# A change to a kernel

A Trainium2 kernel in Tile for eight cores. Each change is traced through the code before it is run; then its result is given, and at the end why.

## The inputs

From the reference program:

~~~python
D_MODEL = 1024
BATCH = 1
SEQ = 512
DEPTH = 1
N_ATTN_HEADS = 8
ATTN_HEAD_DIM = 64
ATTN_WIDTH = N_ATTN_HEADS * ATTN_HEAD_DIM
Q_BLOCK = 128
FORGET_BIAS_OFFSET = 3.0
N_SGU_GROUPS = 8
SGU_GROUP_DIM = 64
SGU_WIDTH = N_SGU_GROUPS * SGU_GROUP_DIM
CHUNK = 128
N_BRANCHES = 2
D_FF = 2816
RMS_EPS = 1e-6
LN_EPS = 1e-5
IN_SIZES = (ATTN_WIDTH, ATTN_WIDTH, ATTN_WIDTH, N_ATTN_HEADS, SGU_WIDTH, SGU_WIDTH, N_BRANCHES * D_MODEL)
IN_WIDTH = sum(IN_SIZES)
SPLIT_POINTS = tuple(sum(IN_SIZES[:i + 1]) for i in range(len(IN_SIZES) - 1))
kernel_name = "macaron_fox_sgu_gated_hybrid"
_drawn_inputs = setup_float32
def setup_float32(seed: int = 0) -> dict:
    key = jax.random.key(0)
    ks = jax.random.split(key, 20)
    f32 = jnp.float32
    def nrm(k, shape, scale):
        return jax.random.normal(k, shape, f32) * scale
    L = DEPTH
    return {
        "x": nrm(ks[0], (BATCH, SEQ, D_MODEL), 1.0),
        "ffn1_norm": 1.0 + nrm(ks[1], (L, D_MODEL), 0.05),
        "ffn1_w_in": nrm(ks[2], (L, D_MODEL, 2 * D_FF), D_MODEL ** -0.5),
        "ffn1_w_out": nrm(ks[3], (L, D_FF, D_MODEL), D_FF ** -0.5),
        "mix_norm": 1.0 + nrm(ks[4], (L, D_MODEL), 0.05),
        "w_in": nrm(ks[5], (L, D_MODEL, IN_WIDTH), D_MODEL ** -0.5),
        "b_forget": FORGET_BIAS_OFFSET + nrm(ks[6], (L, N_ATTN_HEADS), 0.1),
        "b_gate": nrm(ks[7], (L, N_BRANCHES * D_MODEL), 0.1),
        "sgu_ln_gain": 1.0 + nrm(ks[8], (L, SGU_WIDTH), 0.05),
        "sgu_ln_bias": nrm(ks[9], (L, SGU_WIDTH), 0.05),
        "sgu_w_spatial": nrm(ks[10], (L, N_SGU_GROUPS, CHUNK, CHUNK), CHUNK ** -0.5),
        "sgu_b_spatial": 1.0 + nrm(ks[11], (L, N_SGU_GROUPS, CHUNK), 0.1),
        "w_up_attn": nrm(ks[12], (L, ATTN_WIDTH, D_MODEL), ATTN_WIDTH ** -0.5),
        "w_up_sgu": nrm(ks[13], (L, SGU_WIDTH, D_MODEL), SGU_WIDTH ** -0.5),
        "w_out": nrm(ks[14], (L, D_MODEL, D_MODEL), D_MODEL ** -0.5),
        "ffn2_norm": 1.0 + nrm(ks[15], (L, D_MODEL), 0.05),
        "ffn2_w_in": nrm(ks[16], (L, D_MODEL, 2 * D_FF), D_MODEL ** -0.5),
        "ffn2_w_out": nrm(ks[17], (L, D_FF, D_MODEL), D_FF ** -0.5),
        "final_norm": 1.0 + nrm(ks[18], (D_MODEL,), 0.05),
    }
def setup_float32(seed=0):
    import zlib
    import numpy as np
    out = dict(_drawn_inputs(seed))
    spreads = {}
    factors = {'b_forget': 53.872,
     'b_gate': 3.461,
     'sgu_ln_gain': 5.337,
     'sgu_ln_bias': 5.196,
     'ffn2_norm': 3.132}
    for name, (base, spread) in spreads.items():
        noise = np.random.default_rng([zlib.crc32(name.encode()), seed]).standard_normal(out[name].shape)
        drawn = base * np.exp(spread * noise) if base else spread * noise
        out[name] = __import__('jax').numpy.asarray(drawn.astype(out[name].dtype))
    for name, factor in factors.items():
        out[name] = (out[name] * factor).astype(out[name].dtype)
    return out
def setup_inputs():
    return {k: jnp.asarray(v).astype(jnp.bfloat16) for k, v in setup_float32(0).items()}
~~~

## The kernel

This version passes the check below.

~~~python
from concourse import mybir
import concourse.bass as bass
from concourse.masks import make_identity
AX = ("core_a", "core_b", "hbm")
F32 = mybir.dt.float32
BF = mybir.dt.bfloat16
ACT = mybir.ActivationFunctionType
OP = mybir.AluOpType
AXX = mybir.AxisListType.X
G = [list(range(8))]
WJ = [128, 128, 96]
HID = 352
def input_shard_spec():
    return {
        "ffn1_w_out": (None, AX, None),
        "ffn2_w_out": (None, AX, None),
        "sgu_w_spatial": (None, AX, None, None),
        "sgu_b_spatial": (None, AX, None),
        "sgu_ln_gain": (None, AX),
        "sgu_ln_bias": (None, AX),
        "b_forget": (None, AX),
    }
def kernel(tc, ins, outs):
    nc = tc.nc
    out = outs[0][0]
    V, S, P, T, SP = nc.vector, nc.scalar, nc.gpsimd, nc.tensor, nc.sync
    pid = nc.sync.partition_id()
    ET = mybir.EngineType
    from contextlib import ExitStack
    with ExitStack() as es:
        cst = es.enter_context(tc.sbuf_pool(name="cst", bufs=1))
        wk = es.enter_context(tc.sbuf_pool(name="wk", bufs=2))
        ps = es.enter_context(tc.psum_pool(name="ps", bufs=8))
        es.enter_context(tc.manual_schedule(engines={ET.PE, ET.Activation, ET.DVE, ET.SP, ET.Pool}))
        def bank(dtype=F32, n=512):
            return ps.tile([128, n], dtype, name="bank", tag="bank")
        def dep(inst, name):
            tc.add_manual_dep(inst.ins, name, mybir.DependencyInfo(
                mybir.DependencyClass.Sync, mybir.DependencyReason.DATA), reason="load order")
        x = ins["x"][0]
        X0 = cst.tile([128, 8192], BF, name="X0", tag="X0")
        xr = []
        w1 = cst.tile([128, 8, 2, HID], BF, name="w1", tag="wi")
        def win_view(w):
            return w.rearrange("(k p) (two n) -> p k two n", p=128, two=2)
        w1v, w2v = win_view(ins["ffn1_w_in"][0]), win_view(ins["ffn2_w_in"][0])
        for t in range(4):
            xt = X0[:, t * 1024:(t + 1) * 1024]
            (S if t < 2 else SP).dma_start(out=xt, in_=x[t * 128:(t + 1) * 128, :])
            xr.append(xt)
            for k in ((), (0, 1), (2,), (3, 4, 5, 6, 7))[t]:
                SP.dma_start(out=w1[:, k], in_=w1v[:, k, :, bass.ds(pid * HID, HID)])
        warm = cst.tile([128, 512], BF, name="warm")
        V.memset(warm[:], 0.0)
        vec1 = cst.tile([8, 128], BF, name="vec1")
        S.dma_start(out=vec1[:], in_=ins["ffn1_norm"][0].rearrange("(k p) -> k p", p=128))
        def load_wout(nm, w):
            tt = cst.tile([128, 3, 1024], BF, name=nm, tag="wo")
            i_ = SP.dma_start(out=tt[:, 0:2, :], in_=w[0:256, :].rearrange("(j p) n -> p j n", p=128))
            SP.dma_start(out=tt[0:96, 2, :], in_=w[256:352, :])
            return tt, i_
        w1o, _ = load_wout("w1o", ins["ffn1_w_out"][0])
        xo = cst.tile([128, 4, 128], BF, name="xo")
        SP.dma_start(out=xo[:], in_=x.rearrange("(t p) n -> p t n", p=128)[:, :, bass.ds(pid * 128, 128)])
        own4 = cst.tile([4, 128], BF, name="own4")
        SP.dma_start(out=own4[0:2, :], in_=ins["b_gate"][0].rearrange("(two n) -> two n", two=2)[:, bass.ds(pid * 128, 128)])
        SP.dma_start(out=own4[2:3, :], in_=ins["mix_norm"][:, bass.ds(pid * 128, 128)])
        SP.dma_start(out=own4[3:4, :], in_=ins["ffn2_norm"][:, bass.ds(pid * 128, 128)])
        wsp = cst.tile([128, 128], BF, name="wsp")
        SP.dma_start(out=wsp[:], in_=ins["sgu_w_spatial"][0, 0])
        rows1 = cst.tile([1, 320], BF, name="rows1")
        SP.dma_start(out=rows1[:, 0:128], in_=ins["sgu_b_spatial"][0])
        SP.dma_start(out=rows1[:, 128:192], in_=ins["sgu_ln_gain"][0].unsqueeze(0))
        SP.dma_start(out=rows1[:, 192:256], in_=ins["sgu_ln_bias"][0].unsqueeze(0))
        SP.dma_start(out=rows1[:, 256:257], in_=ins["b_forget"][0].unsqueeze(0))
        win = ins["w_in"][0].rearrange("(k p) n -> p k n", p=128)
        wvf = cst.tile([128, 8, 130], BF, name="wvf")
        wqk = cst.tile([128, 8, 128], BF, name="wqk")
        wu = cst.tile([128, 8, 64], BF, name="wu")
        wga = cst.tile([128, 8, 128], BF, name="wga")
        wgs = cst.tile([128, 8, 128], BF, name="wgs")
        wup = cst.tile([128, 8, 128], BF, name="wup")
        wout = cst.tile([128, 8, 128], BF, name="wout")
        g4b = cst.tile([128, 128], BF, name="g4b")
        SP.dma_start(out=wvf[:, :, 0:64], in_=win[:, :, bass.ds(pid * 64 + 1024, 64)])
        SP.dma_start(out=wvf[:, :, 64:128], in_=win[:, :, bass.ds(pid * 64 + 2056, 64)])
        SP.dma_start(out=wvf[:, :, 128:129], in_=win[:, :, bass.ds(pid + 1536, 1)])
        SP.dma_start(out=wqk[:, :, 0:64], in_=win[:, :, bass.ds(pid * 64, 64)])
        SP.dma_start(out=wqk[:, :, 64:128], in_=win[:, :, bass.ds(pid * 64 + 512, 64)])
        SP.dma_start(out=wu[:], in_=win[:, :, bass.ds(pid * 64 + 1544, 64)])
        SP.dma_start(out=wga[:], in_=win[:, :, bass.ds(pid * 128 + 2568, 128)])
        SP.dma_start(out=wgs[:], in_=win[:, :, bass.ds(pid * 128 + 3592, 128)])
        late = []
        def late_load(f):
            late.append(f)
        def up_load(hh):
            v_ = ins[("w_up_attn", "w_up_sgu")[hh]][0].rearrange("(r p) n -> p r n", p=64)
            return SP.dma_start(out=wup[hh * 64:hh * 64 + 64], in_=v_[:, :, bass.ds(pid * 128, 128)])
        w2ov = ins["ffn2_w_out"][0]
        late_load(lambda: [up_load(0), up_load(1)])
        late_load(lambda: [SP.dma_start(out=wout[:], in_=ins["w_out"][0].rearrange("(r p) n -> p r n", p=128)[
            :, :, bass.ds(pid * 128, 128)])])
        for k in range(0, 8, 2):
            late_load(lambda k=k: [SP.dma_start(out=w2[:, k_], in_=w2v[:, k_, :, bass.ds(pid * HID, HID)])
                                   for k_ in (k, k + 1)])
        late_load(lambda: [SP.dma_start(out=w2o[:, 0:2, :], in_=w2ov[0:256, :].rearrange("(j p) n -> p j n", p=128))])
        late_load(lambda: [SP.dma_start(out=w2o[0:96, 2, :], in_=w2ov[256:352, :]),
                           SP.dma_start(out=g4b[:], in_=ins["final_norm"][bass.ds(pid * 128, 128)].partition_broadcast(128))])
        def load_after(name, n=1):
            for i in range(n):
                if late:
                    for inst in late.pop(0)():
                        dep(inst, name)
        ident = cst.tile([128, 128], BF, name="ident")
        make_identity(nc, ident[:])
        identf = cst.tile([128, 128], F32, name="identf")
        P.tensor_copy(identf[:], ident[:])
        onesf = cst.tile([128, 128], F32, name="onesf")
        P.memset(onesf[:], 1.0)
        mhalf = cst.tile([128, 4], F32, name="mhalf")
        P.memset(mhalf[:], -0.5)
        halfI = cst.tile([128, 128], BF, name="halfI")
        quarI = cst.tile([128, 128], BF, name="quarI")
        onem = cst.tile([128, 1], BF, name="onem")
        negf = cst.tile([128, 128], F32, name="negf")
        one1 = cst.tile([1, 1], F32, name="one1")
        oneb = cst.tile([1, 128], BF, name="oneb")
        onec = cst.tile([128, 1], BF, name="onec")
        eps6 = cst.tile([128, 1], F32, name="eps6")
        tri = cst.tile([128, 128], F32, name="tri")
        cmask = cst.tile([128, 128], BF, name="cmask")
        wspm = cst.tile([128, 128], BF, name="wspm")
        P.memset(one1[:], 1.0)
        def constants():
            P.tensor_scalar(halfI[:], ident[:], 0.5, None, OP.mult)
            P.tensor_scalar(quarI[:], ident[:], 0.25, None, OP.mult)
            P.memset(onem[:], 1.0 / 1024)
            P.memset(negf[:], -1.0)
            P.memset(oneb[:], 1.0)
            P.memset(onec[:], 1.0)
            P.memset(eps6[:], 1e-6)
            P.memset(tri[:], 1.0)
            P.affine_select(out=tri[:], in_=tri[:], compare_op=OP.is_ge, fill=0.0, base=0,
                            pattern=[[1, 128]], channel_multiplier=-1)
            P.memset(cmask[:], 0.0)
            P.affine_select(out=cmask[:], in_=cmask[:], compare_op=OP.is_ge, fill=1e30, base=0,
                            pattern=[[-1, 128]], channel_multiplier=1)
            P.affine_select(out=wspm[:], in_=wsp[:], compare_op=OP.is_ge, fill=0.0, base=0,
                            pattern=[[-1, 128]], channel_multiplier=1)
        junk = cst.tile([1, 8], F32, name="junk")
        def table(func):
            S.activation(junk[:, 0:1], one1[:], func)
        def new(nm, shape, dt=F32):
            return cst.tile(shape, dt, name=nm)
        H2 = range(2)
        rcv1 = [new(f"rcv1{h}", [128, 8, 256], BF) for h in H2]
        hg1a = [new(f"hg1a{h}", [128, 8, 256], BF) for h in H2]
        st1a = [new(f"st1a{h}", [128, 8, 2]) for h in H2]
        lsa = [new(f"lsa{h}", [128, 8, 4]) for h in H2]
        ra = [new(f"ra{h}", [128, 8, 256], BF) for h in H2]
        mga = [new(f"mga{h}", [128, 8, 256], BF) for h in H2]
        hg2a = [new(f"hg2a{h}", [128, 8, 256], BF) for h in H2]
        st2a = [new(f"st2a{h}", [128, 8, 2]) for h in H2]
        rcv2 = [new(f"rcv2{t}", [128, 8, 128], BF) for t in range(4)]
        fin = [new(f"fin{t}", [128, 8, 65]) for t in range(4)]
        cc = es.enter_context(tc.collective(
            replica_groups=G, sems=26,
            shared_outs=[b[:] for b in rcv1 + hg1a + st1a + lsa + mga + hg2a + st2a + rcv2 + fin]
            + [ra[h][q * 64:q * 64 + 64] for h in H2 for q in range(2)]))
        sems = list(cc.sems)
        def send(dst, y, gather):
            i0 = len(nc.cur_bb.bb.instructions)
            sem = sems.pop(0)
            if gather:
                inc = cc.remote_dma_broadcast_einops(dst, y, remote_sem=sem, repeat="R p f -> S p R f")
            else:
                inc = cc.remote_dma_broadcast_einops(dst, y, remote_sem=sem, rearrange="R p S f -> S p R f")
            cc.wait_inc(sem, inc, acquire=[dst])
            return nc.cur_bb.bb.instructions[i0].name
        table(ACT.Silu)
        pw = bank()
        for _ in range(6):
            T.matmul(pw[:], lhsT=warm[:, 0:128], rhs=warm[:], start=True, stop=True)
        xg = X0[:, 4096:8192].rearrange("p (k r) -> p k r", k=8)
        ss = cst.tile([128, 4], F32, name="ss")
        pv_ = bank(BF, 1024)
        T.transpose(pv_[:, 0:8], vec1[:], ident[0:8, 0:8])
        g1 = cst.tile([128, 8], F32, name="g1")
        V.tensor_copy(g1[:], pv_[:, 0:8])
        def sq_act(t):
            jk = wk.tile([128, 1024], BF, name="jk", tag="tg")
            S.activation(jk[:], xr[t], ACT.Square, accum_out=ss[:, t:t + 1])
        def sq_dve(t):
            jk3 = wk.tile([128, 1024], BF, name="jk3", tag="sb")
            V.tensor_tensor_reduce(jk3[:], xr[t], xr[t], 1.0, 0.0, OP.mult, OP.add, ss[:, t:t + 1])
        def turn_x0(h, pts, t):
            for k in range(8):
                o = (k % 4) * 256 + t * 128
                T.transpose(pts[k // 4][:, o:o + 128], xr[2 * h + t][:, k * 128:(k + 1) * 128], ident[:])
        def turn_x1(h, pts):
            for k in range(8):
                src = pts[k // 4][:, (k % 4) * 256:(k % 4 + 1) * 256]
                dst = xg[:, k, h * 256:(h + 1) * 256]
                if k % 2 == 0:
                    V.tensor_scalar(dst, src, g1[:, k:k + 1], None, OP.mult)
                else:
                    S.activation(dst, src, ACT.Copy, scale=g1[:, k:k + 1])
        def rows_rstd(nm, h, mean):
            rq = new(f"rq{nm}{h}", [128, 2])
            if nm == "1":
                V.tensor_scalar(rq[:], mean, 1.0 / 1024, 1e-6, OP.mult, OP.add)
            else:
                V.tensor_scalar(rq[:], mean, 1e-6, None, OP.add)
            rr = new(f"rr{nm}{h}", [128, 2])
            P.tensor_tensor(rr[:], rq[:], mhalf[:, 0:2], OP.pow)
            return rr
        def spread(nm, h, rr):
            pb = bank()
            for t in range(2):
                dg = wk.tile([128, 128], F32, name="dg", bufs=4)
                V.tensor_scalar(dg[:], identf[:], rr[:, t:t + 1], None, OP.mult)
                T.matmul(pb[:, t * 128:(t + 1) * 128], lhsT=onesf[:], rhs=dg[:], start=True, stop=True)
            rs = new(f"rs{nm}{h}", [128, 256])
            S.copy(rs[:], pb[:, 0:256])
            return rs
        def evac(nm, h, j, pg, pu, rs, tanh):
            w = WJ[j]
            t1 = wk.tile([128, 256], F32, name="t1")
            V.tensor_tensor(t1[0:w], pg[0:w], rs[0:w], OP.mult)
            s1 = wk.tile([128, 256], BF, name="s1")
            if tanh:
                S.activation(s1[0:w], t1[0:w], ACT.Tanh, scale=0.5)
            else:
                S.activation(s1[0:w], t1[0:w], ACT.Silu)
            t2 = wk.tile([128, 256], BF, name="t2")
            V.tensor_tensor(t2[0:w], pu[0:w], rs[0:w], OP.mult)
            hd = new(f"{nm}h{h}{j}", [128, 256], BF)
            if tanh:
                t3 = wk.tile([128, 256], BF, name="t3")
                V.tensor_tensor(t3[0:w], t1[0:w], t2[0:w], OP.mult)
                V.scalar_tensor_tensor(hd[0:w], s1[0:w], 1.0, t3[0:w], OP.add, OP.mult)
            else:
                V.tensor_tensor(hd[0:w], s1[0:w], t2[0:w], OP.mult)
            return hd
        def in_j(w, j, rhs):
            p = bank()
            for g in range(2):
                for k in range(8):
                    T.matmul(p[0:WJ[j], g * 256:(g + 1) * 256], lhsT=w[:, k, g, j * 128:j * 128 + WJ[j]],
                             rhs=rhs(k), start=k == 0, stop=k == 7)
            return p[:, 0:256], p[:, 256:512]
        def out1(h, hid, dst, cts):
            for c in cts:
                po = bank()
                for kk in range(2):
                    k = 2 * c + kk
                    for j in range(3):
                        w = WJ[j]
                        T.matmul(po[:, kk * 256:(kk + 1) * 256], lhsT=w1o[0:w, j, k * 128:(k + 1) * 128],
                                 rhs=hid[j][0:w, :], start=j == 0, stop=j == 2)
                src = po[:].rearrange("p (s r) -> p s r", s=2)
                if c % 2 == 0:
                    V.tensor_copy(dst[:, 2 * c:2 * c + 2, :], src)
                else:
                    S.copy(dst[:, 2 * c:2 * c + 2, :], src)
        def stat_send(h, hT, dst, nm):
            sq = wk.tile([128, 256], BF, name="sq")
            S.activation(sq[:], hT, ACT.Square)
            pst = bank()
            for t in range(2):
                T.matmul(pst[:, t:t + 1], lhsT=sq[:, t * 128:(t + 1) * 128], rhs=onem[:], start=True, stop=True)
            st = new(f"st{nm}{h}", [128, 2])
            V.tensor_copy(st[:], pst[:, 0:2])
            return send(dst, st[:], True)
        def summed(nm, h, src):
            sm = new(f"sm{nm}{h}", [128, src.shape[2]])
            V.tensor_reduce(sm[:], src.rearrange("p r f -> p f r"), AXX, OP.add)
            return sm
        nbf = cst.tile([128, 1], F32, name="nbf")
        own = cst.tile([128, 4], F32, name="own")
        hbg = cst.tile([128, 4], F32, name="hbg")
        g2, g3 = own[:, 2:3], own[:, 3:4]
        hg3 = hbg[:, 3:4]
        lngb = cst.tile([128, 64], F32, name="lngb")
        wsT = cst.tile([128, 128], BF, name="wsT")
        wsum = cst.tile([1, 128], F32, name="wsum")
        lbf = cst.tile([1, 64], F32, name="lbf")
        Bc = cst.tile([128, 128], BF, name="Bc")
        xoT = cst.tile([128, 512], F32, name="xoT")
        xog = cst.tile([128, 512], F32, name="xog")
        def prep0():
            pb = bank()
            T.matmul(pb[:, 0:4], lhsT=own4[:], rhs=ident[0:4, 0:4], start=True, stop=True)
            T.matmul(pb[:, 4:5], lhsT=oneb[:], rhs=rows1[:, 256:257], start=True, stop=True)
            T.matmul(pb[:, 64:128], lhsT=oneb[:], rhs=rows1[:, 128:192], start=True, stop=True)
            V.tensor_copy(own[:], pb[:, 0:4])
            V.tensor_scalar(nbf[:], pb[:, 4:5], -1.0, None, OP.mult)
            V.tensor_scalar(hbg[:], own[:], 0.5, None, OP.mult)
            V.tensor_copy(lngb[:], pb[:, 64:128])
            pt = bank(BF, 1024)
            for t in range(4):
                T.transpose(pt[:, t * 128:(t + 1) * 128], xo[:, t, :], ident[:])
            T.transpose(pt[:, 512:640], wspm[:], ident[:])
            S.copy(xoT[:], pt[:, 0:512])
            V.tensor_scalar(xog[:], pt[:, 0:512], g2, None, OP.mult)
            V.tensor_copy(wsT[:], pt[:, 512:640])
            V.tensor_copy(lbf[:], rows1[:, 192:256])
        def prep1():
            pws = bank()
            T.matmul(pws[0:1, 0:128], lhsT=onec[:], rhs=wsT[:], start=True, stop=True)
            V.tensor_copy(wsum[:], pws[0:1, 0:128])
        def prep2():
            pB = bank()
            T.matmul(pB[64:128, 0:128], lhsT=lbf[:], rhs=wsum[:], start=True, stop=False)
            T.matmul(pB[64:128, 0:128], lhsT=oneb[:, 0:64], rhs=rows1[:, 0:128], start=False, stop=True)
            S.copy(Bc[64:128], pB[64:128, 0:128])
        pts0 = [bank(BF, 1024) for _ in range(2)]
        turn_x0(0, pts0, 0)
        turn_x0(0, pts0, 1)
        turn_x1(0, pts0)
        sq_act(0)
        sq_dve(1)
        rr1 = [rows_rstd("1", 0, ss[:, 0:2]), None]
        constants()
        rs1 = [None, None]
        accA = [(bank(), bank()) for _ in range(3)]
        for k in range(8):
            for j in range(3):
                for g in range(2):
                    T.matmul(accA[j][g][0:WJ[j], 0:256], lhsT=w1[:, k, g, j * 128:j * 128 + WJ[j]],
                             rhs=xg[:, k, 0:256], start=k == 0, stop=k == 7)
            if k == 2:
                pts1 = [bank(BF, 1024) for _ in range(2)]
                turn_x0(1, pts1, 0)
            if k == 3:
                turn_x0(1, pts1, 1)
                turn_x1(1, pts1)
                sq_act(2)
                sq_dve(3)
            if k == 5:
                rs1[0] = spread("1", 0, rr1[0])
                rr1[1] = rows_rstd("1", 1, ss[:, 2:4])
        hid1 = [[], []]
        for j in range(3):
            hid1[0].append(evac("f1", 0, j, accA[j][0][:, 0:256], accA[j][1][:, 0:256], rs1[0], False))
        xB = lambda k: xg[:, k, 256:512]
        pB0 = in_j(w1, 0, xB)
        rs1[1] = spread("1", 1, rr1[1])
        pB1 = in_j(w1, 1, xB)
        hid1[1].append(evac("f1", 1, 0, *pB0, rs1[1], False))
        y1 = [new(f"y1{h}", [128, 8, 256], BF) for h in H2]
        out1(0, hid1[0], y1[0], range(4))
        i_ = send(rcv1[0][:], y1[0][:], False)
        load_after(i_, 2)
        hid1[1].append(evac("f1", 1, 1, *pB1, rs1[1], False))
        pB2 = in_j(w1, 2, xB)
        hid1[1].append(evac("f1", 1, 2, *pB2, rs1[1], False))
        prep0()
        prep1()
        prep2()
        st = [dict(), dict()]
        def red1(h):
            pr = bank()
            for q in range(8):
                T.matmul(pr[:, 0:256], lhsT=halfI[:], rhs=rcv1[h][:, q, :], start=q == 0, stop=q == 7)
            hg = new(f"hg1{h}", [128, 256], BF)
            V.scalar_tensor_tensor(hg[:], pr[:, 0:256], g2, xog[:, h * 256:(h + 1) * 256], OP.mult, OP.add)
            i_ = send(hg1a[h][:], hg[:], True)
            load_after(i_)
            h1 = new(f"h1{h}", [128, 256])
            V.tensor_tensor(h1[:], pr[:, 0:256], xoT[:, h * 256:(h + 1) * 256], OP.add)
            st[h]["h1"] = h1
            stat_send(h, h1[:], st1a[h][:], "1")
        kT = new("kT", [64, 512], BF)
        cbs = new("cbs", [128, 512])
        vr = new("vr", [128, 4, 64], BF)
        sp = new("sp", [128, 4])
        def proj_rows(h):
            d = st[h]
            d["prow"] = p = bank()
            for t in range(2):
                for k in range(8):
                    T.matmul(p[:, t * 256:t * 256 + 129], lhsT=hg1a[h][:, k, t * 128:(t + 1) * 128], rhs=wvf[:, k, 0:129],
                             start=k == 0, stop=k == 7)
        def proj_cols(h):
            d = st[h]
            d["pqk"] = p = bank()
            for k in range(8):
                T.matmul(p[:, 0:256], lhsT=wqk[:, k, :], rhs=hg1a[h][:, k, :], start=k == 0, stop=k == 7)
            d["pu"] = p = bank()
            for k in range(8):
                T.matmul(p[64:128, 0:256], lhsT=wu[:, k, :], rhs=hg1a[h][:, k, :], start=k == 0, stop=k == 7)
        def proj_gates(h):
            d = st[h]
            d["pg"] = p = bank()
            for gi, w in enumerate((wga, wgs)):
                for k in range(8):
                    T.matmul(p[:, gi * 256:(gi + 1) * 256], lhsT=w[:, k, :], rhs=hg1a[h][:, k, :],
                             start=k == 0, stop=k == 7)
        def rstd2(h):
            d = st[h]
            d["rr"] = rows_rstd("2", h, summed("2", h, st1a[h][:])[:])
        def mix_in(h):
            d = st[h]
            rr, p = d["rr"], d["prow"].rearrange("p (t c) -> p t c", t=2)
            ft = new(f"ft{h}", [128, 2])
            V.scalar_tensor_tensor(ft[:], p[:, :, 128], -1.0, rr[:], OP.mult, OP.mult)
            S.activation(sp[:, 2 * h:2 * h + 2], ft[:], ACT.Softplus, bias=nbf[:])
            table(ACT.Gelu)
            d["rs"] = rs = spread("2", h, rr)
            gv = d["gv"] = new(f"gv{h}", [128, 2, 64])
            lst = new(f"lst{h}", [128, 4])
            for t in range(2):
                S.activation(gv[:, t, :], p[:, t, 64:128], ACT.Gelu, scale=rr[:, t:t + 1], accum_out=lst[:, t:t + 1])
            tu = wk.tile([128, 256], F32, name="tu")
            V.tensor_tensor(tu[64:128], d["pu"][64:128, 0:256], rs[64:128], OP.mult)
            d["gu"] = gu = new(f"gu{h}", [128, 256], BF)
            S.activation(gu[64:128], tu[64:128], ACT.Gelu)
            table(ACT.Exp)
            jv = wk.tile([128, 64], F32, name="jv")
            for t in range(2):
                V.tensor_tensor_reduce(jv[:], gv[:, t, :], gv[:, t, :], 1.0, 0.0, OP.mult, OP.add, lst[:, 2 + t:3 + t])
            send(lsa[h][:], lst[:], True)
            qT = d["qT"] = new(f"qT{h}", [64, 256], BF)
            V.scalar_tensor_tensor(qT[:], d["pqk"][0:64, 0:256], -0.125, rs[0:64], OP.mult, OP.mult)
            V.tensor_tensor(kT[:, h * 256:(h + 1) * 256], d["pqk"][64:128, 0:256], rs[64:128], OP.mult)
            V.tensor_tensor(vr[:, 2 * h:2 * h + 2, :], p[:, :, 0:64], rr[:].unsqueeze(2).to_broadcast([128, 2, 64]), OP.mult)
            gm = new(f"gm{h}", [128, 256])
            if h == 0:
                V.tensor_scalar(gm[:, 0:128], tri[:], sp[:, 0:1], None, OP.mult)
                V.tensor_scalar(gm[:, 128:256], tri[:], sp[:, 1:2], sp[:, 0:1], OP.mult, OP.add)
                pre = d["pre"] = new("pre", [128, 2])
                V.tensor_tensor(pre[:, 0:1], sp[:, 0:1], sp[:, 1:2], OP.add)
            else:
                pre = st[0]["pre"]
                V.tensor_tensor(pre[:, 1:2], pre[:, 0:1], sp[:, 2:3], OP.add)
                for t in range(2):
                    V.tensor_scalar(gm[:, t * 128:(t + 1) * 128], tri[:], sp[:, 2 + t:3 + t], pre[:, t:t + 1], OP.mult, OP.add)
            d["gm"] = gm
        def attend0(h):
            d = st[h]
            pcb = bank()
            for t in range(2):
                T.matmul(pcb[:, t * 128:(t + 1) * 128], lhsT=negf[:], rhs=d["gm"][:, t * 128:(t + 1) * 128],
                         start=True, stop=True)
            V.tensor_copy(cbs[:, h * 256:(h + 1) * 256], pcb[:, 0:256])
            d["pS"] = {}
            for tt in (1, 0):
                t = 2 * h + tt
                w = (t + 1) * 128
                pS = bank()
                T.matmul(pS[:, 0:w], lhsT=d["qT"][:, tt * 128:(tt + 1) * 128], rhs=kT[:, 0:w], start=True, stop=False)
                T.matmul(pS[:, t * 128:w], lhsT=ident[:], rhs=cmask[:], start=False, stop=True)
                d["pS"][tt] = pS
            d["e"] = {}
            for tt in (1, 0):
                w = (2 * h + tt + 1) * 128
                sb = wk.tile([128, 512], F32, name="sb")
                nm = wk.tile([128, 1], F32, name="nm", bufs=4)
                V.tensor_tensor_reduce(sb[:, 0:w], d["pS"][tt][:, 0:w], cbs[:, 0:w], 1.0, 3e38, OP.add, OP.min, nm[:])
                pe = wk.tile([128, 512], BF, name="pe")
                sm = wk.tile([128, 1], F32, name="sm", bufs=4)
                S.activation(pe[:, 0:w], sb[:, 0:w], ACT.Exp, bias=nm[:], scale=-1.0, accum_out=sm[:])
                d["e"][tt] = (pe, sm)
        def attend1(h):
            d = st[h]
            d["pt"] = {}
            for tt in (1, 0):
                t = 2 * h + tt
                w = (t + 1) * 128
                pe, sm = d["e"][tt]
                rm = wk.tile([128, 1], F32, name="rm", bufs=4)
                V.reciprocal(rm[:], sm[:])
                pn = wk.tile([128, 512], BF, name="pn")
                V.tensor_scalar(pn[:, 0:w], pe[:, 0:w], rm[:], None, OP.mult)
                pt = bank(BF, 1024)
                for k in range(t + 1):
                    T.transpose(pt[:, k * 128:(k + 1) * 128], pn[:, k * 128:(k + 1) * 128], ident[:])
                PT = wk.tile([128, 512], BF, name="PT")
                S.copy(PT[:, 0:w], pt[:, 0:w])
                d["pt"][tt] = PT
        def attend2(h):
            d = st[h]
            pA = bank()
            for tt in (1, 0):
                t = 2 * h + tt
                for k in range(t + 1):
                    T.matmul(pA[0:64, tt * 128:(tt + 1) * 128], lhsT=vr[:, k, :],
                             rhs=d["pt"][tt][:, k * 128:(k + 1) * 128], start=k == 0, stop=k == t)
            d["aT"] = aT = new(f"aT{h}", [128, 256], BF)
            V.tensor_copy(aT[0:64], pA[0:64, 0:256])
            i_ = send(ra[h][0:64], aT[0:64], True)
            load_after(i_)
        def sgu0(h):
            d = st[h]
            ls = summed("l", h, lsa[h][:])
            mu = new(f"mu{h}", [128, 2])
            V.tensor_scalar(mu[:], ls[:, 0:2], 1.0 / 512, None, OP.mult)
            mu2 = new(f"mu2{h}", [128, 2])
            V.tensor_tensor(mu2[:], mu[:], mu[:], OP.mult)
            var = new(f"var{h}", [128, 2])
            V.scalar_tensor_tensor(var[:], ls[:, 2:4], 1.0 / 512, mu2[:], OP.mult, OP.subtract)
            V.tensor_scalar(var[:], var[:], 1e-5, None, OP.add)
            rv = new(f"rv{h}", [128, 2])
            P.tensor_tensor(rv[:], var[:], mhalf[:, 0:2], OP.pow)
            zA = new(f"zA{h}", [128, 2, 64])
            for t in range(2):
                V.scalar_tensor_tensor(zA[:, t, :], d["gv"][:, t, :], mu[:, t:t + 1], lngb[:], OP.subtract, OP.mult)
            d["zb"] = zb = new(f"zb{h}", [128, 2, 64], BF)
            V.tensor_tensor(zb[:], zA[:], rv[:].unsqueeze(2).to_broadcast([128, 2, 64]), OP.mult)
        def sgu1(h):
            d = st[h]
            zb = d["zb"]
            pm = bank()
            T.matmul(pm[64:128, 0:256], lhsT=ident[64:128, 64:128],
                     rhs=Bc[64:128].unsqueeze(1).to_broadcast([64, 2, 128]), start=True, stop=False)
            for n in range(2):
                T.matmul(pm[64:128, n * 128:(n + 1) * 128], lhsT=zb[:, n, :], rhs=wsT[:], start=False, stop=n == 1)
            V.tensor_tensor(d["aT"][64:128], pm[64:128, 0:256], d["gu"][64:128], OP.mult)
            i_ = send(ra[h][64:128], d["aT"][64:128], True)
            load_after(i_)
        def gates(h):
            d = st[h]
            tg = wk.tile([128, 2, 256], F32, name="tg")
            V.tensor_tensor(tg[:], d["pg"][:].rearrange("p (g r) -> p g r", g=2),
                            d["rs"][:].unsqueeze(1).to_broadcast([128, 2, 256]), OP.mult)
            th = d["th"] = new(f"th{h}", [128, 2, 256])
            for gi in range(2):
                S.activation(th[:, gi, :], tg[:, gi, :], ACT.Tanh, bias=hbg[:, gi:gi + 1], scale=0.5)
        def up(h):
            d = st[h]
            pu = [bank(), bank()]
            for r in range(8):
                for q in range(2):
                    T.matmul(pu[q][:, 0:256], lhsT=wup[q * 64:q * 64 + 64, r, :], rhs=ra[h][q * 64:q * 64 + 64, r, :],
                             start=r == 0, stop=r == 7)
            m = []
            for q in range(2):
                mq = wk.tile([128, 256], F32, name=f"m{q}")
                V.scalar_tensor_tensor(mq[:], d["th"][:, q, :], 1.0, pu[q][:, 0:256], OP.add, OP.mult)
                m.append(mq)
            mg = new(f"mg{h}", [128, 256], BF)
            V.tensor_tensor(mg[:], m[0][:], m[1][:], OP.add)
            i_ = send(mga[h][:], mg[:], True)
            load_after(i_)
            h1g = d["h1g"] = new(f"h1g{h}", [128, 256])
            V.tensor_scalar(h1g[:], d["h1"][:], g3, None, OP.mult)
        def mix_out(h):
            d = st[h]
            ph = bank()
            for k in range(8):
                T.matmul(ph[:, 0:256], lhsT=wout[:, k, :], rhs=mga[h][:, k, :], start=k == 0, stop=k == 7)
            hg = new(f"hg2{h}", [128, 256], BF)
            V.scalar_tensor_tensor(hg[:], ph[:, 0:256], hg3, d["h1g"][:], OP.mult, OP.add)
            i_ = send(hg2a[h][:], hg[:], True)
            load_after(i_)
            h2 = d["h2"] = new(f"h2{h}", [128, 256])
            V.scalar_tensor_tensor(h2[:], ph[:, 0:256], 0.5, d["h1"][:], OP.mult, OP.add)
            stat_send(h, h2[:], st2a[h][:], "2")
        def rstd3(h):
            d = st[h]
            d["rr3"] = rows_rstd("3", h, summed("3", h, st2a[h][:])[:])
        def residual(h):
            d = st[h]
            pres = bank()
            for t in range(2):
                T.transpose(pres[:, t * 128:(t + 1) * 128], d["h2"][:, t * 128:(t + 1) * 128], identf[:])
            d["h2r"] = h2r = new(f"h2r{h}", [128, 2, 128])
            S.copy(h2r[:], pres[:, 0:256].rearrange("p (t n) -> p t n", t=2))
        def ffn2_in(h, j):
            d = st[h]
            d.setdefault("acc", {})[j] = in_j(w2, j, lambda k: hg2a[h][:, k, :])
        def ffn2_evac(h, j):
            d = st[h]
            if j == 0:
                d["rs3"] = spread("3", h, d["rr3"])
            d.setdefault("hid", []).append(evac("f2", h, j, *d["acc"][j], d["rs3"], True))
        X1 = cst.tile([128, 8192], BF, name="X1", tag="X0")
        y2 = [X1[:, t * 1024:(t + 1) * 1024] for t in range(4)]
        res = [X1[:, (t + 4) * 1024:(t + 5) * 1024].rearrange("p (s f) -> p s f", s=8) for t in range(4)]
        def ffn2_out(t):
            hid, tt = st[t // 2]["hid"], t % 2
            for h in range(2):
                p = bank()
                for j in range(3):
                    w = WJ[j]
                    T.matmul(p[:], lhsT=hid[j][0:w, tt * 128:(tt + 1) * 128], rhs=w2o[0:w, j, h * 512:(h + 1) * 512],
                             start=j == 0, stop=j == 2)
                if h == 0:
                    V.tensor_copy(y2[t][:, 0:512], p[:])
                else:
                    S.copy(y2[t][:, 512:1024], p[:])
            send(rcv2[t][:], y2[t][:].rearrange("p (s f) -> p s f", s=8), False)
        def post2(t):
            pr = bank()
            for q in range(8):
                T.matmul(pr[:, 0:128], lhsT=quarI[:], rhs=rcv2[t][:, q, :], start=q == 0, stop=q == 7)
            hb = new(f"hb{t}", [128, 65])
            h3 = wk.tile([128, 128], F32, name="h3")
            V.tensor_tensor(h3[:], pr[:, 0:128], st[t // 2]["h2r"][:, t % 2, :], OP.add)
            jk = wk.tile([128, 128], BF, name="jk2")
            S.activation(jk[:], h3[:], ACT.Square, accum_out=hb[:, 64:65])
            V.tensor_tensor(hb[:, 0:64].bitcast(BF), h3[:], g4b[:], OP.mult)
            send(fin[t][:], hb[:], True)
        def final(t):
            sm = wk.tile([128, 1], F32, name="fs")
            V.tensor_reduce(sm[:], fin[t][:, :, 64], AXX, OP.add)
            sq = wk.tile([128, 1], F32, name="fq")
            S.activation(sq[:], sm[:], ACT.Sqrt, bias=eps6[:], scale=1.0 / 1024)
            rc = wk.tile([128, 1], F32, name="fr")
            V.reciprocal(rc[:], sq[:])
            V.tensor_scalar(res[t][:], fin[t][:, :, 0:64].bitcast(BF), rc[:], None, OP.mult)
            SP.dma_start(out=out[t * 128:(t + 1) * 128, :], in_=X1[:, (t + 4) * 1024:(t + 5) * 1024])
        w2 = cst.tile([128, 8, 2, HID], BF, name="w2", tag="wi")
        red1(0)
        table(ACT.Softplus)
        out1(1, hid1[1], y1[1], range(4))
        w2o = cst.tile([128, 3, 1024], BF, name="w2o", tag="wo")
        i_ = send(rcv1[1][:], y1[1][:], False)
        load_after(i_)
        proj_rows(0)
        rstd2(0)
        proj_cols(0)
        mix_in(0)
        red1(1)
        attend0(0)
        proj_gates(0)
        attend1(0)
        attend2(0)
        sgu0(0)
        sgu1(0)
        gates(0)
        table(ACT.Softplus)
        rstd2(1)
        proj_rows(1)
        proj_cols(1)
        mix_in(1)
        up(0)
        attend0(1)
        proj_gates(1)
        attend1(1)
        mix_out(0)
        attend2(1)
        sgu0(1)
        sgu1(1)
        gates(1)
        rstd3(0)
        for j in range(3):
            ffn2_in(0, j)
            ffn2_evac(0, j)
            if j == 0:
                up(1)
            if j == 2:
                mix_out(1)
        residual(0)
        ffn2_out(0)
        ffn2_out(1)
        load_after(i_, 9)
        rstd3(1)
        for j in range(3):
            ffn2_in(1, j)
            ffn2_evac(1, j)
            if j == 0:
                post2(0)
            if j == 1:
                post2(1)
        table(ACT.Sqrt)
        residual(1)
        ffn2_out(2)
        ffn2_out(3)
        final(0)
        final(1)
        post2(2)
        post2(3)
        final(2)
        final(3)
~~~

## The check

Each version is built for the chip and then run in the instruction-level simulator with its race detector on. The run must end, and the outputs must be finite and agree with the reference within bounds. A version can fail by a data race, a semaphore race, a deadlock, NaN or inf, wrong values, a read of memory that it has not written, or a refusal by the build. The simulator fills memory that was never written with NaN and refuses most reads of bytes that still belong to an earlier tile. Tile gives a tile its slot at its first write; tiles of one tag take their slots in the order in which the code first writes them, while other ready work may be reordered; a deadlock over slots is found when the kernel is built.

## Change 1, to the kernel above

~~~diff
--- before.py
+++ after.py
@@ -214,12 +214,17 @@
             rr = new(f"rr{nm}{h}", [128, 2])
             P.tensor_tensor(rr[:], rq[:], mhalf[:, 0:2], OP.pow)
             return rr
-        def spread(nm, h, rr):
-            pb = bank()
+        def diag(rr):
+            dgs = []
             for t in range(2):
                 dg = wk.tile([128, 128], F32, name="dg", bufs=4)
                 V.tensor_scalar(dg[:], identf[:], rr[:, t:t + 1], None, OP.mult)
-                T.matmul(pb[:, t * 128:(t + 1) * 128], lhsT=onesf[:], rhs=dg[:], start=True, stop=True)
+                dgs.append(dg)
+            return dgs
+        def spread(nm, h, dgs):
+            pb = bank()
+            for t in range(2):
+                T.matmul(pb[:, t * 128:(t + 1) * 128], lhsT=onesf[:], rhs=dgs[t][:], start=True, stop=True)
             rs = new(f"rs{nm}{h}", [128, 256])
             S.copy(rs[:], pb[:, 0:256])
             return rs
@@ -263,9 +268,11 @@
                     V.tensor_copy(dst[:, 2 * c:2 * c + 2, :], src)
                 else:
                     S.copy(dst[:, 2 * c:2 * c + 2, :], src)
-        def stat_send(h, hT, dst, nm):
+        def squared(hT):
             sq = wk.tile([128, 256], BF, name="sq")
-            S.activation(sq[:], hT, ACT.Square)
+            S.activation(sq[:], hT[:], ACT.Square)
+            return sq
+        def stat_send(h, sq, dst, nm):
             pst = bank()
             for t in range(2):
                 T.matmul(pst[:, t:t + 1], lhsT=sq[:, t * 128:(t + 1) * 128], rhs=onem[:], start=True, stop=True)
@@ -332,21 +339,24 @@
             if k == 2:
                 pts1 = [bank(BF, 1024) for _ in range(2)]
                 turn_x0(1, pts1, 0)
-            if k == 3:
+                dg0 = diag(rr1[0])
+            if k == 4:
                 turn_x0(1, pts1, 1)
                 turn_x1(1, pts1)
-                sq_act(2)
-                sq_dve(3)
-            if k == 5:
-                rs1[0] = spread("1", 0, rr1[0])
-                rr1[1] = rows_rstd("1", 1, ss[:, 2:4])
+            if k == 6:
+                rs1[0] = spread("1", 0, dg0)
         hid1 = [[], []]
         for j in range(3):
             hid1[0].append(evac("f1", 0, j, accA[j][0][:, 0:256], accA[j][1][:, 0:256], rs1[0], False))
+            if j == 0:
+                sq_act(2)
+                sq_dve(3)
+                rr1[1] = rows_rstd("1", 1, ss[:, 2:4])
+        dg1 = diag(rr1[1])
         xB = lambda k: xg[:, k, 256:512]
         pB0 = in_j(w1, 0, xB)
-        rs1[1] = spread("1", 1, rr1[1])
         pB1 = in_j(w1, 1, xB)
+        rs1[1] = spread("1", 1, dg1)
         hid1[1].append(evac("f1", 1, 0, *pB0, rs1[1], False))
         y1 = [new(f"y1{h}", [128, 8, 256], BF) for h in H2]
         out1(0, hid1[0], y1[0], range(4))
@@ -355,9 +365,6 @@
         hid1[1].append(evac("f1", 1, 1, *pB1, rs1[1], False))
         pB2 = in_j(w1, 2, xB)
         hid1[1].append(evac("f1", 1, 2, *pB2, rs1[1], False))
-        prep0()
-        prep1()
-        prep2()
         st = [dict(), dict()]
         def red1(h):
             pr = bank()
@@ -370,7 +377,9 @@
             h1 = new(f"h1{h}", [128, 256])
             V.tensor_tensor(h1[:], pr[:, 0:256], xoT[:, h * 256:(h + 1) * 256], OP.add)
             st[h]["h1"] = h1
-            stat_send(h, h1[:], st1a[h][:], "1")
+            st[h]["sq"] = squared(h1)
+        def red1b(h):
+            stat_send(h, st[h]["sq"], st1a[h][:], "1")
         kT = new("kT", [64, 512], BF)
         cbs = new("cbs", [128, 512])
         vr = new("vr", [128, 4, 64], BF)
@@ -403,28 +412,30 @@
         def mix_in(h):
             d = st[h]
             rr, p = d["rr"], d["prow"].rearrange("p (t c) -> p t c", t=2)
+            dgs = diag(rr)
+            gv = d["gv"] = new(f"gv{h}", [128, 2, 64])
+            lst = new(f"lst{h}", [128, 4])
+            for t in range(2):
+                S.activation(gv[:, t, :], p[:, t, 64:128], ACT.Gelu, scale=rr[:, t:t + 1], accum_out=lst[:, t:t + 1])
             ft = new(f"ft{h}", [128, 2])
             V.scalar_tensor_tensor(ft[:], p[:, :, 128], -1.0, rr[:], OP.mult, OP.mult)
-            S.activation(sp[:, 2 * h:2 * h + 2], ft[:], ACT.Softplus, bias=nbf[:])
-            table(ACT.Gelu)
-            d["rs"] = rs = spread("2", h, rr)
-            gv = d["gv"] = new(f"gv{h}", [128, 2, 64])
-            lst = new(f"lst{h}", [128, 4])
-            for t in range(2):
-                S.activation(gv[:, t, :], p[:, t, 64:128], ACT.Gelu, scale=rr[:, t:t + 1], accum_out=lst[:, t:t + 1])
+            d["rs"] = rs = spread("2", h, dgs)
+            jv = wk.tile([128, 64], F32, name="jv")
+            for t in range(2):
+                V.tensor_tensor_reduce(jv[:], gv[:, t, :], gv[:, t, :], 1.0, 0.0, OP.mult, OP.add, lst[:, 2 + t:3 + t])
+            send(lsa[h][:], lst[:], True)
             tu = wk.tile([128, 256], F32, name="tu")
             V.tensor_tensor(tu[64:128], d["pu"][64:128, 0:256], rs[64:128], OP.mult)
             d["gu"] = gu = new(f"gu{h}", [128, 256], BF)
             S.activation(gu[64:128], tu[64:128], ACT.Gelu)
+            S.activation(sp[:, 2 * h:2 * h + 2], ft[:], ACT.Softplus, bias=nbf[:])
             table(ACT.Exp)
-            jv = wk.tile([128, 64], F32, name="jv")
-            for t in range(2):
-                V.tensor_tensor_reduce(jv[:], gv[:, t, :], gv[:, t, :], 1.0, 0.0, OP.mult, OP.add, lst[:, 2 + t:3 + t])
-            send(lsa[h][:], lst[:], True)
             qT = d["qT"] = new(f"qT{h}", [64, 256], BF)
             V.scalar_tensor_tensor(qT[:], d["pqk"][0:64, 0:256], -0.125, rs[0:64], OP.mult, OP.mult)
             V.tensor_tensor(kT[:, h * 256:(h + 1) * 256], d["pqk"][64:128, 0:256], rs[64:128], OP.mult)
             V.tensor_tensor(vr[:, 2 * h:2 * h + 2, :], p[:, :, 0:64], rr[:].unsqueeze(2).to_broadcast([128, 2, 64]), OP.mult)
+        def forget(h):
+            d = st[h]
             gm = new(f"gm{h}", [128, 256])
             if h == 0:
                 V.tensor_scalar(gm[:, 0:128], tri[:], sp[:, 0:1], None, OP.mult)
@@ -436,14 +447,13 @@
                 V.tensor_tensor(pre[:, 1:2], pre[:, 0:1], sp[:, 2:3], OP.add)
                 for t in range(2):
                     V.tensor_scalar(gm[:, t * 128:(t + 1) * 128], tri[:], sp[:, 2 + t:3 + t], pre[:, t:t + 1], OP.mult, OP.add)
-            d["gm"] = gm
-        def attend0(h):
-            d = st[h]
             pcb = bank()
             for t in range(2):
-                T.matmul(pcb[:, t * 128:(t + 1) * 128], lhsT=negf[:], rhs=d["gm"][:, t * 128:(t + 1) * 128],
+                T.matmul(pcb[:, t * 128:(t + 1) * 128], lhsT=negf[:], rhs=gm[:, t * 128:(t + 1) * 128],
                          start=True, stop=True)
             V.tensor_copy(cbs[:, h * 256:(h + 1) * 256], pcb[:, 0:256])
+        def attend0(h):
+            d = st[h]
             d["pS"] = {}
             for tt in (1, 0):
                 t = 2 * h + tt
@@ -452,6 +462,8 @@
                 T.matmul(pS[:, 0:w], lhsT=d["qT"][:, tt * 128:(tt + 1) * 128], rhs=kT[:, 0:w], start=True, stop=False)
                 T.matmul(pS[:, t * 128:w], lhsT=ident[:], rhs=cmask[:], start=False, stop=True)
                 d["pS"][tt] = pS
+        def attend0b(h):
+            d = st[h]
             d["e"] = {}
             for tt in (1, 0):
                 w = (2 * h + tt + 1) * 128
@@ -556,7 +568,9 @@
             load_after(i_)
             h2 = d["h2"] = new(f"h2{h}", [128, 256])
             V.scalar_tensor_tensor(h2[:], ph[:, 0:256], 0.5, d["h1"][:], OP.mult, OP.add)
-            stat_send(h, h2[:], st2a[h][:], "2")
+            d["sq"] = squared(h2)
+        def mix_out_b(h):
+            stat_send(h, st[h]["sq"], st2a[h][:], "2")
         def rstd3(h):
             d = st[h]
             d["rr3"] = rows_rstd("3", h, summed("3", h, st2a[h][:])[:])
@@ -573,7 +587,7 @@
         def ffn2_evac(h, j):
             d = st[h]
             if j == 0:
-                d["rs3"] = spread("3", h, d["rr3"])
+                d["rs3"] = spread("3", h, diag(d["rr3"]))
             d.setdefault("hid", []).append(evac("f2", h, j, *d["acc"][j], d["rs3"], True))
         X1 = cst.tile([128, 8192], BF, name="X1", tag="X0")
         y2 = [X1[:, t * 1024:(t + 1) * 1024] for t in range(4)]
@@ -611,40 +625,57 @@
             V.reciprocal(rc[:], sq[:])
             V.tensor_scalar(res[t][:], fin[t][:, :, 0:64].bitcast(BF), rc[:], None, OP.mult)
             SP.dma_start(out=out[t * 128:(t + 1) * 128, :], in_=X1[:, (t + 4) * 1024:(t + 5) * 1024])
+        def warmth(n):
+            pw = bank()
+            for _ in range(n):
+                T.matmul(pw[:, 0:256], lhsT=warm[:, 0:128], rhs=warm[:, 0:256], start=True, stop=True)
+        prep0()
         w2 = cst.tile([128, 8, 2, HID], BF, name="w2", tag="wi")
+        warmth(6)
         red1(0)
-        table(ACT.Softplus)
-        out1(1, hid1[1], y1[1], range(4))
+        table(ACT.Gelu)
+        prep1()
+        out1(1, hid1[1], y1[1], (0, 1))
+        red1b(0)
+        prep2()
+        out1(1, hid1[1], y1[1], (2, 3))
         w2o = cst.tile([128, 3, 1024], BF, name="w2o", tag="wo")
         i_ = send(rcv1[1][:], y1[1][:], False)
         load_after(i_)
+        rstd2(0)
         proj_rows(0)
-        rstd2(0)
         proj_cols(0)
         mix_in(0)
         red1(1)
+        red1b(1)
         attend0(0)
+        forget(0)
+        attend0b(0)
         proj_gates(0)
         attend1(0)
         attend2(0)
         sgu0(0)
         sgu1(0)
         gates(0)
-        table(ACT.Softplus)
+        table(ACT.Gelu)
         rstd2(1)
         proj_rows(1)
         proj_cols(1)
         mix_in(1)
+        attend0(1)
         up(0)
-        attend0(1)
+        forget(1)
+        attend0b(1)
         proj_gates(1)
         attend1(1)
         mix_out(0)
         attend2(1)
+        mix_out_b(0)
         sgu0(1)
         sgu1(1)
         gates(1)
         rstd3(0)
+        load_after(i_, 9)
         for j in range(3):
             ffn2_in(0, j)
             ffn2_evac(0, j)
@@ -653,9 +684,9 @@
             if j == 2:
                 mix_out(1)
         residual(0)
+        mix_out_b(1)
         ffn2_out(0)
         ffn2_out(1)
-        load_after(i_, 9)
         rstd3(1)
         for j in range(3):
             ffn2_in(1, j)
~~~

### Trace

1. The diff, in order.
 - `spread` split: `diag(rr)` writes two `dg` tiles (wk, bufs=4); `spread(nm, h, dgs)` does the matmuls into one `bank`.
 - `stat_send` split: `squared(hT)` writes `sq` (wk, bufs=2); `stat_send` takes `sq`.
 - First FFN: `dg0` at k==2, second half of `turn_x0`/`turn_x1` at k==4, `spread` at k==6; `sq_act(2)`, `sq_dve(3)`, `rr1[1]` after evac j==0; `dg1` after the evacs; `rs1[1]` after pB1.
 - The three prep calls move down; `red1` gives `red1`/`red1b`.
 - `mix_in` reordered; `forget` takes gm, pcb, cbs; `attend0` becomes `attend0`/`attend0b`.
 - `mix_out` gives `mix_out_b`; `ffn2_evac` calls `diag`; new `warmth`; main sequence reordered; `load_after(i_, 9)` moves.

2. `dg` slots. Code order is dg0 (two), dg1 (two), `mix_in(0)` (two), and so on. The fifth needs dg0 released, whose last reader is `spread("1", 0, dg0)` at k==6, long before `mix_in(0)`. dg1's reader, `rs1[1] = spread("1", 1, dg1)`, also precedes it. At most four are live. The operand `dgs[t][:]` is the same F32 [128,128] tile slice. Closed.

3. PSUM in the k loop, where eight banks are tight. `pw`, `pv_` and the two pts0 banks are last accessed before the loop. k==0 first-writes six accA banks, live to the evacs. At k==2 `turn_x0(1, pts1, 0)` first-writes both pts1 banks (k<4 goes to pts[0], the rest to pts[1]): 6+2 = 8. Does anything first-write a ninth while both are live? `diag` has no PSUM. At k==4 `turn_x1(1, pts1)` reads both halves and frees both. At k==6 `pb` of `spread` takes one: 7 live. The release waits on DVE and ACT reads queued before k==6, which wait on PE transposes at k==2 and k==4. No cycle.

4. Same place, engine queues. DVE at k==2 runs dg0, needing `rr1[0]` from Pool. That Pool pow is coded before `constants()` and needs only `rq` and `mhalf`. PE at k==6 waits on dg0, which is earlier in the DVE queue than `turn_x1(1)`. Closed.

5. Who fills the B half of `xg` before `pB0`? `turn_x1(1, pts1)` at k==4 writes columns 256..511 for all eight k; `xB` is read after the loop. The pts1 columns `o=(k%4)*256+t*128` are filled for t=0 at k==2 and t=1 at k==4, both before that read. The loop itself reads only columns 0..255.

6. `ss[:, 2:4]`: `sq_act(2)` writes column 2 and `sq_dve(3)` column 3 after evac j==0, then `rows_rstd("1", 1, ss[:, 2:4])` reads. Then `dg1 = diag(rr1[1])`, then `spread`. Sources are X0 columns 2048..4095, disjoint from `xg` at 4096..8191. Tag "tg" gets its second `jk` and "sb" its second `jk3`, two slots each; later tiles find them released. `rs1[1]` is written before `evac("f1", 1, 0, ...)` reads it.

7. Banks after the loop. The three evacs release accA before pB0 in code order. Then pB0, pB1 and the spread bank make three; evac(1,0) frees pB0; out1 adds four consumed in turn, with pB1 held; pB2 follows. The peak stays below eight.

8. The preps. `prep0()` now precedes `red1(0)`, which reads `g2`, `xog`, `xoT`. `prep1()` reads `wsT` (prep0) and `onec` (constants). `prep2()` reads `lbf` (prep0) and `wsum` (prep1); its `Bc` is first read in `sgu1(0)`. Every name has its writer first.

9. `warmth(6)`: `warm` was zeroed by `V.memset(warm[:], 0.0)` over [128,512]; BF operands, N=256, output F32 in one bank of its own, each with start=True. Nothing reads it, so its six writers are its only accessors and it frees afterwards. Six writes on one PE queue land in issue order, as the PSUM page of the Trainium skill states.

10. Late loads. The list has eight entries: wup, wout, four w2 pairs, w2o[0:2], w2o tail with g4b. Pops: two after rcv1[0]; `red1(0)` takes w2 k=0,1; after rcv1[1] k=2,3; `red1(1)` k=4,5; `attend2(0)` k=6,7; `sgu1(0)` w2o[0:2]; `up(0)` the last. `w2 = cst.tile` precedes `red1(0)`, and w1's last read, `in_j(w1, 2, xB)`, is earlier. `w2o` is bound after the second out1 call, w1o's last reader, and first written at `sgu1(0)`. The moved `load_after(i_, 9)` finds an empty list. All of w2 is loaded in code order before `ffn2_in(0, 0)`.

11. `out1(1, ..., (0, 1))` then `(2, 3)` fill y1[1] slices 0..3 and 4..7, both before `send(rcv1[1][:], y1[1][:], False)`.

12. `sq`, two slots. Tile 1: `red1(0)` to `red1b(0)`. Tile 2: `red1(1)` to `red1b(1)`. Tile 3: `mix_out(0)` to `mix_out_b(0)`. Tile 4: `mix_out(1)` to `mix_out_b(1)`. No two lifetimes overlap in code. `squared(h1)` receives a tile and slices it with `hT[:]`; `st[h]["sq"]` and `d["sq"]` are read after they are set.

13. Sends and semaphores: rcv1, hg1a, st1a, lsa 2 each = 8; ra 4; mga, hg2a, st2a 6; rcv2 and fin 8: total 26, matching `sems=26`. Each send pops its own. Do receivers come after? `red1b(0)` precedes `rstd2(0)`; `red1b(1)` precedes `rstd2(1)`; `mix_out_b(0)` precedes `rstd3(0)`; `mix_out_b(1)` precedes `rstd3(1)`. All cores run the same order, so a wait sits behind its own core's send and no cross-core cycle appears. The engine carrying `wait_inc` is not printed, but code order satisfies every wait whichever it is.

14. `mix_in`. `rstd2(0)` sets d["rr"] before it. Gelu on ACT reads `p[:, t, 64:128]`, while DVE reads `p[:, :, 128]` for `ft`. Could these collide in one bank? The Trainium skill's PSUM page warns that reads against reads collide too. Both are views of one tile, and Tile serializes two engines on one bank within a tensor. `lst[:, 0:2]` comes from the Gelu accumulators and `lst[:, 2:4]` from the reduces, both before `send(lsa[h][:], lst[:], True)`. `rs` is written by `spread` before `tu`. Softplus runs after `ft` and writes `sp` before `forget`. prow, pqk, pu and the spread bank make four banks.

15. `forget` and attention. `attend0` reads qT, kT, ident, cmask, none from `forget`. `forget(0)` writes `gm` and cbs 0..255, then `attend0b(0)` reads at most 256 columns. For h=1, `pre[:, 0:1]` comes from `forget(0)`, and `attend0b(1)` reads up to 512 columns, filled by both calls. `gm` is now local with one name per h. Banks around h=1: two pS, two `up(0)` banks freed by the `mq` ops, pcb: five. Then pg, two pt, ph, pA, pst: still within eight, pS being freed in `attend0b(1)`.

16. Tail: `ffn2_in` bank, `diag`, `spread` bank, evac; `up(1)` adds two; `mix_out(1)` one; residual, pst and ffn2_out follow in turn. `h2` exists before `squared(h2)`. No new SBUF tile names and no changed shapes, so space is unchanged.

17. Weighing: the riskiest access is the first write of `pb` at k==6 with accA holding six banks. It closes by `turn_x1(1, pts1)` at k==4 releasing both pts1 banks. Moved values keep their formulas, and each reader follows its writer. No fault was found; the forecast is a pass.

Verdict before the run: it passes the check (chance of passing: 88 in 100).

### Result

The version passed the check.

## Why change 1 passed

A near version deadlocked:

~~~text
concourse.bass_interp.DeadlockException: Deadlock detected!
Tile bank_337 (needed by I-338, InstMatmult from kernel.py::227) is waiting for a slot of tag 'bank' (without tag= or offset=, a tile's tag is its name) of pool 'ps' (bufs=8); all of that tag's slots are held by bank_279, bank_280, bank_281, bank_282, bank_283, bank_284, bank_303, bank_304.
If the tiles on a line above must be live at the same time, raise bufs= for their tag or give some of them another tag.
Core 0, ins I-339, InstMatmult from kernel.py::227 deadlocked waiting for instruction I-338, InstMatmult from kernel.py::227 to start in instruction I-339
[cut]
~~~

From that version to this one:

~~~diff
--- before.py
+++ after.py
@@ -343,6 +343,7 @@
             if k == 4:
                 turn_x0(1, pts1, 1)
+                turn_x1(1, pts1)
+            if k == 6:
                 rs1[0] = spread("1", 0, dg0)
-                turn_x1(1, pts1)
         hid1 = [[], []]
         for j in range(3):
~~~

The tight place is the bank count in the k loop. `ps` has `bufs=8`. At k==0 the six `accA` banks are first written and stay live to the evacs; at k==2 `turn_x0(1, pts1, 0)` takes the last two. `spread` needs one more for `pb`. In this version `turn_x1(1, pts1)` at k==4 comes before `rs1[0] = spread("1", 0, dg0)` at k==6, so both `pts1` banks are read and released first, leaving six plus one.

The near version put `spread` ahead of `turn_x1` at k==4. Its message names `bank_337`, needed at `kernel.py::227`, which counts to the matmul of `spread`, so it is `pb`. Eight banks are held: `bank_279` to `bank_284`, the six of `accA`, and `bank_303`, `bank_304`, the two of `pts1`; the 18 numbers between them fit the 18 matmuls of k==0 to k==2. Under `manual_schedule`, `S.copy(rs[:], pb[:, 0:256])` stands on ACT before the odd-k `S.activation` reads of `turn_x1`, and each `pts1` bank has such reads (1, 3 and 5, 7). The copy waits for the matmul, the matmul for a bank, the bank for reads behind the copy. `accA` cannot free either: its remaining matmuls stand behind `spread` on PE.

The rule, a ninth tile waits until one of eight is released, comes from the code's `bufs=8` and the message. The kernel before the change kept it with `turn_x1` at k==3 and `spread` at k==5.

The trace in hindsight. The forecast was right. Step 3 decided it: six plus two is eight, and `turn_x1` at k==4 leaves six, seven with `pb` at k==6. It also named the ACT reads queued before k==6, the order that the near version broke. Step 4 closed the DVE and PE order around `dg0`.

One premise, in step 13, is false; the counts hold. Recounted: 8 late loads, 26 sends against `sems=26`, four `dg` slots, two `sq` slots.

Step 13 is false where it gives the wait an engine, "The engine carrying `wait_inc` is not printed": as called here `wait_inc` executes nothing and holds no engine, and this core's later accesses to the acquired buffers wait. Its order of sends before readers stands. The pass settles the doubts over slots and send order in the simulator. Behaviour on a chip is not run.

To carry over. When a PSUM-using helper is moved within a loop whose accumulators and staging tiles fill every bank of a tag, check that the staging tiles' last reads are coded before the helper's first write, on each in-order queue involved.
